# A change to a kernel

A Trainium2 kernel in Tile for eight cores. Each change is traced through the code before it is run; then its result is given, and at the end why.

## The inputs

From the reference program:

~~~python
D_MODEL = 2048
BATCH = 1
SEQ = 256
DEPTH = 1
D_FF = 5632
GLA_HEADS = 4
GLA_DK = 128
GLA_DV = 256
GLA_CHUNK = 64
GLA_GATE_RANK = 16
GLA_GATE_NORMALIZER = 16.0
MOBA_HEADS = 8
MOBA_HEAD_DIM = 128
MOBA_BLOCK = 256
MOBA_TOPK = 3
MOBA_QUERY_CHUNK = 16
ALIBI_MAX_BIAS = 8.0
NORM_EPS = 1e-6
GLA_QK_WIDTH = GLA_HEADS * GLA_DK
GLA_V_WIDTH = GLA_HEADS * GLA_DV
MOBA_WIDTH = MOBA_HEADS * MOBA_HEAD_DIM
MIX_WIDTH = GLA_V_WIDTH + MOBA_WIDTH
IN_SIZES = (GLA_QK_WIDTH, GLA_QK_WIDTH, GLA_V_WIDTH, GLA_V_WIDTH, GLA_GATE_RANK, MOBA_WIDTH, MOBA_WIDTH, MOBA_WIDTH)
IN_WIDTH = 2 * GLA_QK_WIDTH + 2 * GLA_V_WIDTH + GLA_GATE_RANK + 3 * MOBA_WIDTH
kernel_name = "hybrid_gla_moba_macaron_layer"
_drawn_inputs = setup_float32
def setup_float32(seed: int = 0) -> dict:
    key = jax.random.key(0)
    ks = jax.random.split(key, 18)
    L = DEPTH
    def normal(k, shape, fan_in):
        return jax.random.normal(k, shape, jnp.float32) * (fan_in ** -0.5)
    def gain(k, shape):
        return 1.0 + 0.05 * jax.random.normal(k, shape, jnp.float32)
    return {
        "x": jax.random.normal(ks[0], (BATCH, SEQ, D_MODEL), jnp.float32),
        "ffn1_pre_norm": gain(ks[1], (L, D_MODEL)),
        "ffn1_w_gate": normal(ks[2], (L, D_MODEL, D_FF), D_MODEL),
        "ffn1_w_up": normal(ks[3], (L, D_MODEL, D_FF), D_MODEL),
        "ffn1_w_down": normal(ks[4], (L, D_FF, D_MODEL), D_FF),
        "ffn1_post_norm": gain(ks[5], (L, D_MODEL)),
        "mix_pre_norm": gain(ks[6], (L, D_MODEL)),
        "w_in": normal(ks[7], (L, D_MODEL, IN_WIDTH), D_MODEL),
        "gla_w_decay_up": normal(ks[8], (L, GLA_GATE_RANK, GLA_QK_WIDTH), GLA_GATE_RANK),
        "gla_b_decay": 0.05 * jax.random.normal(ks[9], (L, GLA_QK_WIDTH), jnp.float32),
        "gla_out_norm": gain(ks[10], (L, GLA_DV)),
        "w_out": normal(ks[11], (L, MIX_WIDTH, D_MODEL), MIX_WIDTH),
        "mix_post_norm": gain(ks[12], (L, D_MODEL)),
        "ffn2_pre_norm": gain(ks[13], (L, D_MODEL)),
        "ffn2_w_gate": normal(ks[14], (L, D_MODEL, D_FF), D_MODEL),
        "ffn2_w_up": normal(ks[15], (L, D_MODEL, D_FF), D_MODEL),
        "ffn2_w_down": normal(ks[16], (L, D_FF, D_MODEL), D_FF),
        "ffn2_post_norm": gain(ks[17], (L, D_MODEL)),
    }
def setup_float32(seed=0):
    import zlib
    import numpy as np
    out = dict(_drawn_inputs(seed))
    spreads = {}
    factors = {'gla_b_decay': 4.357, 'ffn2_post_norm': 3.577}
    for name, (base, spread) in spreads.items():
        noise = np.random.default_rng([zlib.crc32(name.encode()), seed]).standard_normal(out[name].shape)
        drawn = base * np.exp(spread * noise) if base else spread * noise
        out[name] = jnp.asarray(drawn.astype(out[name].dtype))
    for name, factor in factors.items():
        out[name] = (out[name] * factor).astype(out[name].dtype)
    return out
def setup_inputs():
    return {k: jnp.asarray(v).astype(jnp.bfloat16) for k, v in setup_float32(0).items()}
~~~

## The kernel

This version passes the check below.

~~~python
import contextlib
from collections import deque
import ml_dtypes
import numpy as np
import concourse.bass as bass
from concourse import mybir
from concourse.libnrt import PhysicalAddress
from concourse.replica_groups import get_dma_mask_from_physical, logical_to_physical_core_id
C8 = ("core_a", "core_b", "hbm")
BF = mybir.dt.bfloat16
F32 = mybir.dt.float32
AF = mybir.ActivationFunctionType
ALU = mybir.AluOpType
AX = mybir.AxisListType
GROUPS = [list(range(8))]
D = 2048
FF = 704
EPS = 1e-6
def input_shard_spec():
    return {
        "ffn1_w_gate": (None, None, C8),
        "ffn1_w_up": (None, None, C8),
        "ffn1_w_down": (None, C8, None),
        "ffn2_w_gate": (None, None, C8),
        "ffn2_w_up": (None, None, C8),
        "ffn2_w_down": (None, C8, None),
        "gla_w_decay_up": (None, None, ("core_a", "core_b")),
        "gla_b_decay": (None, ("core_a", "core_b")),
        "gla_out_norm": (None, "hbm"),
    }
def const_tables():
    t = np.arange(128)
    s = np.arange(256)
    da = np.where(t[:, None] >= s[None, :128], s[None, :128] - t[:, None], -1e30)
    db = np.where(t[:, None] + 128 >= s[None, :], s[None, :] - t[:, None] - 128, -1e30)
    f32 = np.concatenate(
        [
            da,
            db,
            (t[:, None] <= t[None, :]) / 16.0,
            (t[:, None] <= t[None, :]) * 1.0,
            (t[:, None] // 8 == t[None, :] // 8) * 1.0,
        ],
        axis=1,
    ).astype(np.float32)
    small = np.concatenate(
        [np.eye(128), (t[:, None] % 16 == np.arange(16)[None, :]) * 1.0], axis=1
    ).astype(ml_dtypes.bfloat16)
    core = np.zeros((8, 128, 16), np.float32)
    for c in range(8):
        core[c, :, 0] = 2.0 ** (-(c + 1))
        core[c, :, 1] = 128.0 ** -0.5 if c % 2 == 0 else 1.0
        core[c, :, 8 + 2 * (c // 2)] = 1.0
        core[c, :, 8 + 2 * (c // 2) + 1] = 1.0
    return f32, small, core.reshape(8 * 128, 16)
def kernel(tc, ins, outs):
    nc = tc.nc
    f32_np, small_np, core_np = const_tables()
    ftab = nc.inline_tensor(f32_np, name="ftab")
    stab = nc.inline_tensor(small_np, name="stab")
    ctab = nc.inline_tensor(core_np, name="ctab")
    pid = nc.sync.partition_id()
    vpid = nc.vector.partition_id()
    spid = nc.scalar.partition_id()
    out2d = outs[0][0]
    with contextlib.ExitStack() as es:
        nc.scalar.preload_act_table_set("natural_log_exp_and_others")
        cp = es.enter_context(tc.sbuf_pool(name="const", bufs=1))
        wp = es.enter_context(tc.sbuf_pool(name="weights", bufs=1))
        sp = es.enter_context(tc.sbuf_pool(name="acts", bufs=1))
        tp = es.enter_context(tc.sbuf_pool(name="tmp", bufs=2))
        pgu = es.enter_context(tc.psum_pool(name="pgu", bufs=2))
        pdn = es.enter_context(tc.psum_pool(name="pdn", bufs=4))
        psm = es.enter_context(tc.psum_pool(name="psm", bufs=2))
        xsb = sp.tile([128, 2, D], BF, name="xsb")
        xin = ins["x"][0].rearrange("(h p) d -> p h d", p=128)
        nc.sync.dma_start(out=xsb[:, 0, :], in_=xin[:, 0, :])
        small = cp.tile([128, 144], BF, name="small")
        nc.scalar.dma_start(out=small[:], in_=stab[:, :])
        idb = small[:, 0:128]
        sel = small[:, 128:144]
        norms_bf = cp.tile([128, 6, 16], BF, name="norms_bf")
        NORMS = ["ffn1_pre_norm", "ffn1_post_norm", "mix_pre_norm", "mix_post_norm", "ffn2_pre_norm", "ffn2_post_norm"]
        nc.scalar.dma_start(out=norms_bf[:, 0, :], in_=ins[NORMS[0]][0].rearrange("(p k) -> p k", p=128))
        nc.sync.dma_start(out=xsb[:, 1, :], in_=xin[:, 1, :])
        fcon = cp.tile([128, f32_np.shape[1]], F32, name="fcon")
        DA = fcon[:, 0:128]
        DB = fcon[:, 128:384]
        UT = fcon[:, 384:512]
        CM = fcon[:, 512:640]
        TM = fcon[:, 640:768]
        ccon = cp.tile([128, 16], F32, name="ccon")
        pending = deque()
        last = [None]
        clock = [0.0]
        dma_t = [36.5]
        hold = [0]
        popped = [0]
        sent = [None, None]
        def start(us, out, in_, now):
            if now:
                nc.sync.dma_start(out=out, in_=in_)
            else:
                pending.append((us, out, in_))
        def flush(n):
            for _ in range(n):
                us, out, in_ = pending.popleft()
                popped[0] += 1
                nc.sync.dma_start(out=out, in_=in_)
        def after(inst, other, why):
            tc.add_manual_dep(
                inst.ins,
                other.ins.name,
                mybir.DependencyInfo(mybir.DependencyClass.Sync, mybir.DependencyReason.DATA),
                reason=why,
            )
        def pop():
            us, out, in_ = pending.popleft()
            popped[0] += 1
            d = nc.sync.dma_start(out=out, in_=in_)
            after(d, last[0], "pace")
            if sent[0] is not None:
                after(d, sent[0], "queue")
            sent[0], sent[1] = sent[1], d
            dma_t[0] = max(dma_t[0], clock[0]) + us
        def pump():
            while pending and hold[0] == 0 and dma_t[0] < clock[0] + 1.0:
                pop()
        def need(left):
            while len(pending) > left:
                pop()
        def need_win():
            while pending and popped[0] < tail:
                pop()
        def load_ffn(pre, now):
            g3 = ins[pre + "_w_gate"][0].rearrange("(p k) n -> p k n", p=128)
            u3 = ins[pre + "_w_up"][0].rearrange("(p k) n -> p k n", p=128)
            wd = ins[pre + "_w_down"][0]
            tx = wp.tile([128, 16, 768], BF, name="tx")
            ty = wp.tile([128, 16, 640], BF, name="ty")
            for a, b in ((0, 8), (8, 16)):
                start(2.0, tx[:, a:b, 0:320], g3[:, a:b, 0:320], now)
            for a, b in ((0, 8), (8, 16)):
                start(1.6, ty[:, a:b, 0:256], u3[:, a:b, 0:256], now)
            for a in range(0, 16, 4):
                start(1.2, ty[:, a : a + 4, 256:640], g3[:, a : a + 4, 320:704], now)
                start(1.4, tx[:, a : a + 4, 320:768], u3[:, a : a + 4, 256:704], now)
            wds = []
            for c in range(5):
                w = wp.tile([128, D], BF, name=f"wd{c}")
                r0 = c * 128 + (64 if c >= 2 else 0)
                start(1.6, w[:], wd[r0 : r0 + 128, :], now)
                wds.append(w)
            w = wp.tile([128, 1024], BF, name="wd5")
            start(0.4, w[0:64, :], wd[256:320, 0:1024], now)
            start(0.4, w[64:128, :], wd[256:320, 1024:2048], now)
            wds.append(w)
            return tx, ty, wds
        W1 = load_ffn("ffn1", True)
        for i in range(1, 6):
            nc.sync.dma_start(out=norms_bf[:, i, :], in_=ins[NORMS[i]][0].rearrange("(p k) -> p k", p=128))
        nc.sync.dma_start(out=fcon[:], in_=ftab[:, :])
        nc.sync.dma_start(out=ccon[:], in_=ctab[bass.ds(pid * 128, 128), :])
        SLOPE = ccon[:, 0:1]
        PSC = ccon[:, 1:2]
        PMASK = ccon[:, 8:16]
        wdb = cp.tile([32, 128], BF, name="wdb")
        nc.sync.dma_start(out=wdb[0:16, :], in_=ins["gla_w_decay_up"][0])
        nc.sync.dma_start(out=wdb[16:17, :], in_=ins["gla_b_decay"][:, :])
        gnb = cp.tile([128, 128], BF, name="gnb")
        nc.sync.dma_start(out=gnb[:], in_=ins["gla_out_norm"][0:1, :].to_broadcast([128, 128]))
        w_in = ins["w_in"][0]
        win = wp.tile([128, 16, 784], BF, name="win")
        wo = wp.tile([128, 2, D], BF, name="wo")
        hd = pid // 2
        par = pid % 2
        def load_win(us, dst, off, n, a, b):
            src = w_in[:, off : off + n] if isinstance(off, int) else w_in[:, bass.ds(off, n)]
            start(us, win[:, a:b, dst : dst + n], src.rearrange("(p k) n -> p k n", p=128)[:, a:b, :], False)
        WT2, WF1, WT1, WF2 = 0, 144, 272, 528
        load_win(0.5, 128, 3072, 16, 0, 16)
        for a in (0, 8):
            load_win(1.5, 0, pid * 128 + 5136, 128, a, a + 8)
        for a in (0, 8):
            load_win(1.5, WF1, par * 512 + hd * 128, 128, a, a + 8)
        for a in (0, 8):
            load_win(1.6, WT1, par * 1024 + hd * 256 + 1024, 256, a, a + 8)
        for a in (0, 8):
            load_win(1.6, WF2, par * 1024 + hd * 256 + 3088, 256, a, a + 8)
        flush(4)
        wtok_bf = cp.tile([128, 3, 256], BF, name="wtok_bf")
        for i, nm in enumerate(NORMS[1::2]):
            nc.sync.dma_start(
                out=wtok_bf[:, i, :],
                in_=ins[nm][0].rearrange("(j c) -> j c", c=256).unsqueeze(0).to_broadcast([16, 8, 256]),
            )
        xtok = cp.tile([128, 2, 256], BF, name="xtok")
        for h in range(2):
            nc.sync.dma_start(
                out=xtok[:, h, :],
                in_=ins["x"][0, bass.ds(pid * 16 + h * 128, 16), :].rearrange("t (j c) -> (t j) c", c=256),
            )
        tail = len(pending)
        start(1.6, wo[:, 0, :], ins["w_out"][0, bass.ds(pid * 128, 128), :], False)
        start(1.6, wo[:, 1, :], ins["w_out"][0, bass.ds(pid * 128 + 1024, 128), :], False)
        onesf = cp.tile([128, 128], F32, name="onesf")
        nc.gpsimd.memset(onesf[:], 1.0)
        epst = cp.tile([128, 1], F32, name="epst")
        nc.gpsimd.memset(epst[:], EPS)
        lnh = cp.tile([128, 1], F32, name="lnh")
        nc.gpsimd.memset(lnh[:], float(np.log(0.5)))
        def rsqrt(out, in_, n, mul=1.0):
            nc.scalar.activation(out, in_, AF.Ln, bias=epst[:], scale=1.0 / n)
            nc.scalar.activation(out, out, AF.Exp, scale=-0.5, bias=0.0 if mul == 1.0 else lnh[:])
        nw = cp.tile([128, 6, 16], F32, name="nw")
        nc.scalar.copy(nw[:, 0, :], norms_bf[:, 0, :])
        def nwb(i):
            return nw[:, i, :].unsqueeze(2).to_broadcast([128, 16, 16])
        class PE:
            @staticmethod
            def matmul(*a, **kw):
                last[0] = nc.tensor.matmul(*a, **kw)
            @staticmethod
            def transpose(*a, **kw):
                last[0] = nc.tensor.transpose(*a, **kw)
        done = {}
        streams = []
        def spawn(prio, gen):
            streams.append([prio, 0.0, None, gen])
            streams.sort(key=lambda e: e[0])
        def run():
            while streams:
                pump()
                best = None
                for e in streams:
                    if e[2] is not None:
                        if e[2] not in done:
                            continue
                        e[1], e[2] = max(e[1], done[e[2]]), None
                    if e[1] <= clock[0]:
                        best = e
                        break
                if best is None:
                    clock[0] = min(e[1] for e in streams if e[2] is None)
                    continue
                try:
                    kind, val = next(best[3])
                except StopIteration:
                    streams.remove(best)
                    continue
                if kind == "c":
                    clock[0] += val
                elif kind == "w":
                    best[1] = clock[0] + val
                else:
                    best[2] = val
        xT = sp.tile([128, 16, 256], BF, name="xT")
        selq = cp.tile([128, 8, 128], BF, name="selq")
        nc.gpsimd.memset(selq[:], 0.0)
        for j in range(8):
            nc.gpsimd.tensor_copy(selq[:, j, j::8], sel)
        htok = [xtok[:, h, :] for h in range(2)]
        hres = [sp.tile([128, 16, 16], F32, name=f"hres{h}") for h in range(2)]
        rbc1 = sp.tile([128, 256], F32, name="rbc1")
        rcol1 = [sp.tile([128, 1], F32, name=f"rcol1_{h}") for h in range(2)]
        def startup():
            ssqs = []
            yield ("w", 3.9)
            for h in range(2):
                for g in range(4):
                    if h == 0 or g >= 2:
                        pt = pdn.tile([128, 4, 128], BF, name="dn")
                    else:
                        pt = psm.tile([128, 4, 128], BF, name="sm")
                    for k in range(4):
                        PE.transpose(pt[:, k, :], xsb[:, h, g * 4 + k :: 16], idb)
                    c = h * 128
                    if (h, g) in ((0, 1), (1, 1), (1, 3)):
                        for k in range(4):
                            nc.scalar.mul(xT[:, g * 4 + k, c : c + 128], pt[:, k, :], nw[:, 0, g * 4 + k : g * 4 + k + 1])
                        nc.scalar.copy(hres[h][:, g * 4 : g * 4 + 4, :], pt[:, :, bass.ds(spid * 16, 16)])
                    else:
                        nc.vector.tensor_tensor(
                            xT[:, g * 4 : g * 4 + 4, c : c + 128],
                            pt[:],
                            nw[:, 0, g * 4 : g * 4 + 4].unsqueeze(2).to_broadcast([128, 4, 128]),
                            op=ALU.mult,
                        )
                        nc.vector.tensor_copy(hres[h][:, g * 4 : g * 4 + 4, :], pt[:, :, bass.ds(vpid * 16, 16)])
                    yield ("c", 0.45)
            done["xT"] = clock[0] + 1.0
            for h in range(2):
                ssq = tp.tile([128, 1], F32, name="xssq")
                junk = tp.tile([128, D], BF, name="src")
                nc.scalar.activation(junk[:], xsb[:, h, :], AF.Square, accum_out=ssq[:])
                ssqs.append(ssq)
            for h in range(2):
                rsqrt(rcol1[h][:], ssqs[h][:], D)
            yield ("w", 4.0)
            for h in range(2):
                dg = tp.tile([128, 128], F32, name="dg")
                nc.vector.tensor_scalar(dg[:], idb, ssqs[h][:], None, op0=ALU.mult)
                pb = psm.tile([128, 128], F32, name="sm")
                PE.matmul(pb[:], lhsT=onesf[:], rhs=dg[:], start=True, stop=True)
                rsqrt(rbc1[:, h * 128 : h * 128 + 128], pb[:], D)
                yield ("c", 0.3)
            for i, sc in enumerate([1.0, 0.5, 1.0, 1.0, 1.0, 0.5]):
                if i:
                    nc.scalar.mul(nw[:, i, :], norms_bf[:, i, :], sc)
            nc.scalar.copy(gnw[:], gnb[:])
            done["rbc1"] = clock[0]
        def gu_weight(W, b, which, k):
            tx, ty, _ = W
            if b == 5:
                return tx[:, k, 256:384]
            if b < 2:
                return (tx if which == 0 else ty)[:, k, b * 128 : b * 128 + 128]
            if which == 0:
                return ty[:, k, b * 128 : b * 128 + 128]
            return tx[:, k, 128 + b * 128 : 256 + b * 128]
        def gu_evac(p, b, n, rbc, aT, col):
            if b < 5:
                g, u, m = p[:, 0, :], p[:, 1, :], 128
            else:
                g, u, m = p[0:64, 0, :], p[64:128, 0, :], 64
            t1 = tp.tile([128, n], F32, name="t1")
            nc.vector.tensor_tensor(t1[0:m, :], g, rbc[0:m, :], op=ALU.mult)
            gm = tp.tile([128, n], F32, name="gm")
            nc.vector.tensor_tensor(gm[0:m, :], t1[0:m, :], u, op=ALU.mult)
            e = tp.tile([128, n], F32, name="e")
            nc.scalar.activation(e[0:m, :], t1[0:m, :], AF.Exp, scale=-1.0)
            nc.vector.tensor_scalar(e[0:m, :], e[0:m, :], 1.0, None, op0=ALU.add)
            nc.vector.reciprocal(e[0:m, :], e[0:m, :])
            nc.vector.tensor_tensor(aT[0:m, b, col : col + n], gm[0:m, :], e[0:m, :], op=ALU.mult)
            if b == 5:
                nc.vector.tensor_tensor(aT[64:128, b, col : col + n], gm[0:m, :], e[0:m, :], op=ALU.mult)
        def gu_block(W, b, rhs, n, rbc, aT, col):
            p = pgu.tile([128, 2, n], F32, name="gu")
            for which in range(2 if b < 5 else 1):
                for k in range(16):
                    PE.matmul(p[:, which, :], lhsT=gu_weight(W, b, which, k), rhs=rhs(k), start=k == 0, stop=k == 15)
                yield ("c", 16 * n / 1950.0)
            gu_evac(p, b, n, rbc(), aT, col)
        def down(W, aT, col, rcol, src, early=0):
            wds = W[2]
            ps = [pdn.tile([128, 512], F32, name="dn") for _ in range(4)]
            def mm(c, i):
                PE.matmul(
                    ps[i][:], lhsT=aT[:, c, col : col + 128], rhs=wds[c][:, i * 512 : i * 512 + 512], start=c == 0, stop=False
                )
            for c in range(early):
                for i in range(4):
                    mm(c, i)
                yield ("c", 4 * 512 / 1950.0)
            for j in range(2):
                for c in range(early, 5):
                    mm(c, j)
                    mm(c, j + 2)
                    yield ("c", 2 * 512 / 1950.0)
                for i in (j, j + 2):
                    r0 = 64 * (i // 2)
                    PE.matmul(
                        ps[i][:],
                        lhsT=aT[r0 : r0 + 64, 5, col : col + 128],
                        rhs=wds[5][r0 : r0 + 64, j * 512 : j * 512 + 512],
                        start=False,
                        stop=True,
                    )
                nc.vector.tensor_scalar(src[:, j * 512 : j * 512 + 512], ps[j][:], rcol[:], None, op0=ALU.mult)
                nc.scalar.activation(src[:, j * 512 + 1024 : j * 512 + 1536], ps[j + 2][:], AF.Copy, scale=rcol[:])
                yield ("c", 0.35)
        nex = [0]
        def exchange_rs(src):
            nex[0] += 1
            rv = sp.tile([128, D], BF, name="rv", bufs=2)
            with tc.collective(replica_groups=GROUPS, shared_outs=[rv[:]], sems=1, stream=f"rs{nex[0]}") as cc:
                inc = cc.remote_dma_broadcast_einops(
                    rv[:], src[:], remote_sem=cc.sems[0], rearrange="R (S a) c -> S (R a) c"
                )
                cc.wait_inc(cc.sems[0], inc, acquire=[rv[:]])
            return rv
        def exchange_ag(pay, n, h):
            nex[0] += 1
            ag = sp.tile([128, 8, n], F32, name=f"ag_h{h}")
            with tc.collective(replica_groups=GROUPS, shared_outs=[ag[:]], sems=1, stream=f"ag{nex[0]}") as cc:
                inc = cc.remote_dma_broadcast_einops(ag[:], pay, remote_sem=cc.sems[0], repeat="R p c -> S p R c")
                cc.wait_inc(cc.sems[0], inc, acquire=[ag[:]])
            return ag
        def colsum(dst, sq):
            nc.vector.tensor_reduce(dst, sq.rearrange("p k a -> p a k"), axis=AX.X, op=ALU.add)
        def token_norm(rv, h, i, out):
            pr = psm.tile([128, 256], F32, name="sm")
            for j in range(8):
                PE.matmul(pr[:], lhsT=selq[:, j, :], rhs=rv[:, j * 256 : j * 256 + 256], start=j == 0, stop=j == 7)
            yield ("c", 1.05)
            sq = tp.tile([128, 256], F32, name="sq")
            cs = tp.tile([128, 1], F32, name="cst")
            nc.scalar.activation(sq[:], pr[:], AF.Square, accum_out=cs[:])
            fw = tp.tile([128, 256], F32, name="fw")
            nc.vector.tensor_tensor(fw[:], pr[:], wtok_bf[:, i, :], op=ALU.mult)
            yield ("w", 0.6)
            pn = psm.tile([128, 1], F32, name="sm")
            PE.matmul(pn[:], lhsT=TM, rhs=cs[:], start=True, stop=True)
            r = tp.tile([128, 1], F32, name="rt")
            rsqrt(r[:], pn[:], D, 1.0 if i == 1 else 0.5)
            nc.vector.scalar_tensor_tensor(out, fw[:], r[:], htok[h], op0=ALU.mult, op1=ALU.add)
        def keep_tokens(rv, h, i):
            ht = sp.tile([128, 256], F32, name=f"htok{h}", bufs=2)
            yield from token_norm(rv, h, i, ht[:])
            htok[h] = ht[:]
        def reduce_norm(src, h, ipost, ipre, key, res):
            rv = exchange_rs(src)
            yield ("w", 3.3)
            if ipre is None:
                pay = tp.tile([128, 128], F32, name="payf")
                yield from token_norm(rv, h, 2, pay[:].bitcast(BF))
                yield ("w", 1.0)
                res[h] = exchange_ag(pay[:], 128, h)
                done[key] = clock[0] + 3.0
                return
            hr = hres[h]
            pr = psm.tile([128, 16, 16], F32, name="sm")
            for k in range(16):
                PE.matmul(pr[:, k, :], lhsT=rv[:, k::16], rhs=sel, start=True, stop=True)
            yield ("c", 0.95)
            sq = tp.tile([128, 16, 16], F32, name="sq")
            nc.scalar.activation(sq[:], pr[:], AF.Square)
            cs = tp.tile([128, 16], F32, name="cs")
            colsum(cs[:], sq[:])
            fw = tp.tile([128, 16, 16], F32, name="fw")
            nc.vector.tensor_tensor(fw[:], pr[:], nwb(ipost), op=ALU.mult)
            yield ("w", 1.0)
            pn = psm.tile([128, 16], F32, name="sm")
            PE.matmul(pn[:], lhsT=onesf[:], rhs=cs[:], start=True, stop=True)
            r = tp.tile([128, 16], F32, name="r")
            rsqrt(r[:], pn[:], D)
            nc.vector.tensor_tensor(fw[:], fw[:], r[:].unsqueeze(1).to_broadcast([128, 16, 16]), op=ALU.mult)
            nc.vector.tensor_tensor(hr[:], fw[:], hr[:], op=ALU.add)
            pay = tp.tile([128, 16, 9], F32, name="pay")
            pv = pay[:].rearrange("p a k -> p (a k)")
            pb = pv.bitcast(BF).rearrange("p (a k) -> p k a", k=18)
            sq2 = tp.tile([128, 16, 16], F32, name="sq")
            nc.scalar.activation(sq2[:], hr[:], AF.Square)
            nc.vector.tensor_tensor(pb[:, 0:16, :], hr[:], nwb(ipre), op=ALU.mult)
            colsum(pay[:, :, 8], sq2[:])
            yield ("w", 1.8)
            res[h] = exchange_ag(pv, 144, h)
            done[key] = clock[0] + 3.0
            yield from keep_tokens(rv, h, ipost // 2)
        def stats(ag):
            sst = tp.tile([128, 128], F32, name="sst")
            nc.vector.tensor_copy(sst[:], ag[:].rearrange("p r c -> p (r c)")[:, 8::9])
            flat = sst[:]
            p1 = psm.tile([128, 128], F32, name="sm")
            PE.matmul(p1[:], lhsT=onesf[:], rhs=flat, start=True, stop=True)
            rbc = tp.tile([128, 128], F32, name="rbc")
            rsqrt(rbc[:], p1[:], D)
            p2 = psm.tile([128, 1], F32, name="sm")
            PE.matmul(p2[:], lhsT=flat, rhs=onesf[:, 0:1], start=True, stop=True)
            rcol = tp.tile([128, 1], F32, name="rcol")
            rsqrt(rcol[:], p2[:], D)
            return rbc, rcol
        def ag_rhs(ag):
            v = ag[:].rearrange("p r c -> p (r c)").bitcast(BF)
            return lambda k: v[:, k::18]
        aT = sp.tile([128, 6, 256], BF, name="aT")
        NB2 = 3
        ag1 = [None, None]
        ag2 = [None, None]
        agf = [None, None]
        def ffn1():
            yield ("until", "xT")
            ps = [pgu.tile([128, 2, 256], F32, name="gu") for _ in range(2)]
            for which in range(2):
                for b, k0, k1 in ((0, 0, 8), (1, 0, 8), (0, 8, 16), (1, 8, 16)) if which == 0 else ((0, 0, 16), (1, 0, 16)):
                    for k in range(k0, k1):
                        PE.matmul(
                            ps[b][:, which, :],
                            lhsT=gu_weight(W1, b, which, k),
                            rhs=xT[:, k, :],
                            start=k == 0,
                            stop=k == 15,
                        )
                    yield ("c", (k1 - k0) * 0.131)
                    if which == 1:
                        if b == 0:
                            yield ("until", "rbc1")
                        gu_evac(ps[b], b, 256, rbc1[:], aT, 0)
            for b in range(2, NB2):
                yield from gu_block(W1, b, lambda k: xT[:, k, :], 256, lambda: rbc1[:], aT, 0)
            for h in range(2):
                c = h * 128
                for b in range(NB2, 6):
                    yield from gu_block(
                        W1, b, lambda k: xT[:, k, c : c + 128], 128, lambda: rbc1[:, c : c + 128], aT, c
                    )
                src = tp.tile([128, D], BF, name="src")
                yield from down(W1, aT, c, rcol1[h], src, early=4 if h == 0 else 0)
                spawn(1 + h, reduce_norm(src, h, 1, 2, f"ag1_{h}", ag1))
            W2[0] = load_ffn("ffn2", False)
        glrT = sp.tile([32, 2, 128], BF, name="glrT")
        nc.gpsimd.memset(glrT[:], 1.0)
        ATm = sp.tile([128, 3, 128], BF, name="ATm")
        nc.gpsimd.memset(ATm[:], 0.0)
        gnw = cp.tile([128, 128], F32, name="gnw")
        gv = [sp.tile([128, 128], BF, name=f"gv{h}") for h in range(2)]
        mv = [sp.tile([128, 128], BF, name=f"mv{h}") for h in range(2)]
        mkT = sp.tile([128, 256], BF, name="mkT")
        kxA = sp.tile([128, 128], BF, name="kxA")
        oTs = [sp.tile([128, 2, 128], BF, name=f"oT{h}") for h in range(2)]
        sc = 128.0 ** -0.5
        def fblock(rhs, o):
            p = pgu.tile([128, 128], F32, name="gu")
            for k in range(16):
                PE.matmul(p[:], lhsT=win[:, k, o : o + 128], rhs=rhs(k), start=k == 0, stop=k == 15)
            return p
        vpar = vpid % 2
        W2 = [None]
        def pair_exchange(h, which, snd, n):
            rcv = sp.tile([128, n], BF, name=f"rcv{which}{h}")
            with tc.collective(replica_groups=GROUPS, shared_outs=[rcv[:]], sems=1, stream=f"pair{which}{h}") as cc:
                for arm in tc.SwitchCoreId([mybir.EngineType.Pool], n=128):
                    here = arm.pa.phys
                    there = logical_to_physical_core_id(arm.logical ^ 1, arm.node_id_4, trn_type="TRN2")
                    pa = PhysicalAddress.from_phys(there)
                    cc.remote_dma(
                        rcv[:],
                        snd[:],
                        remote_sem=cc.sems[0],
                        pid=pa.pnc,
                        routing_id=arm.pa.rid,
                        dma_engine_mask=get_dma_mask_from_physical(here, there),
                    )
                cc.wait_inc(cc.sems[0], 16, acquire=[rcv[:]])
            return rcv
        def mixer(h):
            yield ("until", f"ag1_{h}")
            ag = ag1[h]
            rhs = ag_rhs(ag)
            if h == 0:
                need_win()
            ysb = tp.tile([128, 2, 3, 128], BF, name="ysb")
            snd = tp.tile([128, 3, 128], BF, name="snd")
            pt2 = pdn.tile([128, 144], F32, name="dn")
            for k in range(16):
                PE.matmul(pt2[:], lhsT=rhs(k), rhs=win[:, k, WT2 : WT2 + 144], start=k == 0, stop=k == 15)
            rbc, rcol = stats(ag)
            yield ("c", 1.6)
            glr = tp.tile([128, 16], BF, name="glr")
            nc.vector.tensor_scalar(glr[:], pt2[:, 128:144], rcol[:], None, op0=ALU.mult)
            gt = {}
            spawn(3 + h, gla(h, glr, gt))
            nc.vector.tensor_scalar(mv[h][:], pt2[:, 0:128], rcol[:], None, op0=ALU.mult)
            pf1 = fblock(rhs, WF1)
            nc.vector.scalar_tensor_tensor(snd[:, 0, :], pf1[:], PSC, rbc[:], op0=ALU.mult, op1=ALU.mult)
            yield ("c", 1.05)
            pt1 = pdn.tile([128, 2, 128], F32, name="dn")
            for k in range(16):
                PE.matmul(
                    pt1[:].rearrange("p a b -> p (a b)"),
                    lhsT=rhs(k),
                    rhs=win[:, k, WT1 : WT1 + 256],
                    start=k == 0,
                    stop=k == 15,
                )
            nc.vector.tensor_scalar(snd[:, 1, :], pt1[:, bass.ds(1 - vpar, 1), :], rcol[:], None, op0=ALU.mult)
            rcv1 = pair_exchange(h, "a", snd[:, 0:2, :].rearrange("p a b -> p (a b)"), 256)
            nc.vector.tensor_scalar(ysb[:, bass.ds(vpar, 1), 1, :], pt1[:, bass.ds(vpar, 1), :], rcol[:], None, op0=ALU.mult)
            nc.vector.tensor_copy(ysb[:, bass.ds(vpar, 1), 0, :], snd[:, 0, :])
            yield ("c", 2.1)
            spawn(3 + h, gla_in(h, gt, ysb, rcv1))
            pf2 = pgu.tile([128, 2, 128], F32, name="gu")
            for i in range(2):
                for k in range(16):
                    PE.matmul(
                        pf2[:, i, :],
                        lhsT=win[:, k, WF2 + i * 128 : WF2 + i * 128 + 128],
                        rhs=rhs(k),
                        start=k == 0,
                        stop=k == 15,
                    )
            nc.vector.scalar_tensor_tensor(
                snd[:, 2, :], pf2[:, bass.ds(1 - vpar, 1), :], PSC, rbc[:], op0=ALU.mult, op1=ALU.mult
            )
            rcv2 = pair_exchange(h, "b", snd[:, 2, :], 128)
            nc.vector.scalar_tensor_tensor(
                ysb[:, bass.ds(vpar, 1), 2, :], pf2[:, bass.ds(vpar, 1), :], PSC, rbc[:], op0=ALU.mult, op1=ALU.mult
            )
            yield ("c", 2.1)
            spawn(5 + h, moba(h, ysb, rcv2))
            yield ("until", f"moba{h}")
            yield ("until", f"gla{h}")
            oT = oTs[h]
            src = tp.tile([128, D], BF, name="src")
            for j in range(4):
                p = pdn.tile([128, 512], F32, name="dn")
                for i in (1, 0):
                    PE.matmul(
                        p[:], lhsT=oT[:, i, :], rhs=wo[:, i, j * 512 : j * 512 + 512], start=i == 1, stop=i == 0
                    )
                if j % 2 == 0:
                    nc.vector.tensor_copy(src[:, j * 512 : j * 512 + 512], p[:])
                else:
                    nc.scalar.copy(src[:, j * 512 : j * 512 + 512], p[:])
                yield ("c", 0.52)
            spawn(1 + h, reduce_norm(src, h, 3, 4, f"ag2_{h}", ag2))
        def gla_in(h, gt, ysb, rcv):
            yield ("w", 1.3)
            nc.vector.tensor_copy(ysb[:, bass.ds(1 - vpar, 1), 0:2, :].rearrange("p o a b -> p (o a b)"), rcv[:])
            gt["qs"], gt["ks"] = ysb[:, 0, 0, :], ysb[:, 1, 0, :]
            done[f"qk{h}"] = clock[0] + 0.2
            yield ("w", 0.3)
            nc.scalar.copy(gv[h][:], ysb[:, 0, 1, :])
            gsrc = ysb[:, 1, 1, :]
            ge = tp.tile([128, 128], F32, name="ge")
            nc.scalar.activation(ge[:], gsrc, AF.Exp, scale=-1.0)
            nc.vector.tensor_scalar(ge[:], ge[:], 1.0, None, op0=ALU.add)
            nc.vector.reciprocal(ge[:], ge[:])
            gw = tp.tile([128, 128], F32, name="gw")
            nc.vector.tensor_tensor(gw[:], gsrc, gnw[:], op=ALU.mult)
            nc.vector.tensor_tensor(gw[:], gw[:], ge[:], op=ALU.mult)
            gt["gw"] = gw
        def gla(h, glr, gt):
            yield ("w", 0.3)
            pg = psm.tile([16, 128], BF, name="sm")
            PE.transpose(pg[:], glr[:], idb)
            nc.vector.tensor_copy(glrT[0:16, h, :], pg[:])
            yield ("w", 0.5)
            pz = psm.tile([128, 128], F32, name="sm")
            PE.matmul(pz[:], lhsT=glrT[0:17, h, :], rhs=wdb[0:17, :], start=True, stop=True)
            az = tp.tile([128, 128], F32, name="az")
            nc.scalar.activation(az[:], pz[:], AF.Abs)
            nc.scalar.activation(az[:], az[:], AF.Exp, scale=-1.0)
            nc.scalar.activation(az[:], az[:], AF.Ln, bias=1.0)
            la = tp.tile([128, 128], F32, name="la")
            nc.vector.scalar_tensor_tensor(la[:], pz[:], 0.0, az[:], op0=ALU.min, op1=ALU.subtract)
            yield ("w", 1.8)
            pG = psm.tile([128, 128], F32, name="sm")
            PE.matmul(pG[:], lhsT=la[:], rhs=UT, start=True, stop=True)
            G = tp.tile([128, 128], F32, name="G")
            nc.vector.tensor_copy(G[:], pG[:])
            nG = tp.tile([128, 2], F32, name="nG")
            nc.vector.tensor_scalar(nG[:], G[:, 31:128:64], -1.0, None, op0=ALU.mult)
            eq = tp.tile([128, 128], F32, name="eq")
            ek = tp.tile([128, 192], F32, name="ek")
            ex = tp.tile([128, 128], F32, name="ex")
            for c in range(2):
                nc.scalar.activation(eq[:, c * 64 : c * 64 + 64], G[:, c * 64 : c * 64 + 64], AF.Exp, bias=nG[:, c : c + 1])
            nc.scalar.activation(ek[:, 0:64], G[:, 0:64], AF.Exp, bias=G[:, 31:32], scale=-1.0)
            nc.scalar.activation(ek[:, 64:192], G[:], AF.Exp, bias=G[:, 95:96], scale=-1.0)
            if h == 0:
                nc.scalar.activation(ex[:], G[:], AF.Exp, bias=G[:, 127:128], scale=-1.0)
            else:
                nc.scalar.activation(ex[:], G[:], AF.Exp)
            yield ("w", 2.0)
            yield ("until", f"qk{h}")
            qs, ks = gt["qs"], gt["ks"]
            qe = tp.tile([128, 128], BF, name="qe")
            nc.vector.tensor_tensor(qe[:], qs, eq[:], op=ALU.mult)
            kd = tp.tile([128, 192], BF, name="kd")
            nc.vector.tensor_tensor(kd[:, 0:64], gt["ks"][:, 0:64], ek[:, 0:64], op=ALU.mult)
            nc.vector.tensor_tensor(kd[:, 64:192], ks, ek[:, 64:192], op=ALU.mult)
            qx = tp.tile([128, 128], BF, name="qx")
            if h == 0:
                nc.vector.tensor_tensor(kxA[:], ks, ex[:], op=ALU.mult)
            else:
                nc.vector.tensor_tensor(qx[:], qs, ex[:], op=ALU.mult)
            yield ("w", 0.9)
            pA = psm.tile([128, 128], F32, name="sm")
            PE.matmul(pA[0:64, 0:64], lhsT=kd[:, 0:64], rhs=qe[:, 0:64], start=True, stop=True)
            PE.matmul(pA[:, 64:128], lhsT=kd[:, 64:192], rhs=qe[:, 64:128], start=True, stop=True)
            nc.vector.tensor_tensor(ATm[0:64, h, 0:64], pA[0:64, 0:64], CM[0:64, 0:64], op=ALU.mult)
            nc.vector.tensor_tensor(ATm[:, h, 64:128], pA[:, 64:128], CM[:, 64:128], op=ALU.mult)
            if h == 1:
                pX = psm.tile([128, 128], F32, name="sm")
                PE.matmul(pX[:], lhsT=kxA[:], rhs=qx[:], start=True, stop=True)
                nc.scalar.copy(ATm[:, 2, :], pX[:])
            yield ("c", 0.2)
            yield ("w", 0.8)
            po = psm.tile([128, 128], F32, name="sm")
            if h == 0:
                PE.matmul(po[:], lhsT=ATm[:, 0, :], rhs=gv[0][:], start=True, stop=True)
            else:
                PE.matmul(po[:], lhsT=ATm[:, 2, :], rhs=gv[0][:], start=True, stop=False)
                PE.matmul(po[:], lhsT=ATm[:, 1, :], rhs=gv[1][:], start=False, stop=True)
            osq = tp.tile([128, 128], F32, name="osq")
            oss = tp.tile([128, 1], F32, name="oss")
            nc.scalar.activation(osq[:], po[:], AF.Square, accum_out=oss[:])
            osb = tp.tile([128, 128], F32, name="osb")
            nc.vector.tensor_tensor(osb[:], po[:], gt["gw"][:], op=ALU.mult)
            t8 = sp.tile([128, 8], F32, name=f"t8_{h}")
            with tc.collective(replica_groups=GROUPS, shared_outs=[t8[:]], sems=1, stream=f"t8_{h}") as cc:
                inc = cc.remote_dma_broadcast_einops(t8[:], oss[:], remote_sem=cc.sems[0], repeat="R p c -> S p (R c)")
                cc.wait_inc(cc.sems[0], inc, acquire=[t8[:]])
            yield ("w", 4.0)
            pr8 = tp.tile([128, 8], F32, name="pr8")
            prs = tp.tile([128, 1], F32, name="prs")
            nc.vector.scalar_tensor_tensor(pr8[:], t8[:], 1.0, PMASK, op0=ALU.mult, op1=ALU.mult, accum_out=prs[:])
            rr = tp.tile([128, 1], F32, name="rr")
            rsqrt(rr[:], prs[:], 256)
            og = tp.tile([128, 128], BF, name="og")
            nc.vector.tensor_scalar(og[:], osb[:], rr[:], None, op0=ALU.mult)
            yield ("w", 0.5)
            poT = psm.tile([128, 128], BF, name="sm")
            PE.transpose(poT[:], og[:], idb)
            nc.vector.tensor_copy(oTs[h][:, 0, :], poT[:])
            done[f"gla{h}"] = clock[0] + 0.4
        def moba(h, ysb, rcv):
            yield ("w", 1.6)
            nc.vector.tensor_copy(ysb[:, bass.ds(1 - vpar, 1), 2, :], rcv[:])
            mq = ysb[:, 0, 2, :]
            nc.vector.tensor_copy(mkT[:, h * 128 : h * 128 + 128], ysb[:, 1, 2, :])
            yield ("w", 0.5)
            ns = 128 * (h + 1)
            pS = pdn.tile([128, 256], F32, name="dn")
            PE.matmul(pS[:, 0:ns], lhsT=mq, rhs=mkT[:, 0:ns], start=True, stop=True)
            L = tp.tile([128, 256], F32, name="L")
            nc.vector.scalar_tensor_tensor(
                L[:, 0:ns], DA if h == 0 else DB, SLOPE, pS[:, 0:ns], op0=ALU.mult, op1=ALU.add
            )
            nmx = tp.tile([128, 1], F32, name="nmx")
            nc.vector.tensor_reduce(nmx[:], L[:, 0:ns], axis=AX.X, op=ALU.max, negate=True)
            P = tp.tile([128, 256], F32, name="P")
            psu = tp.tile([128, 1], F32, name="psu")
            nc.scalar.activation(P[:, 0:ns], L[:, 0:ns], AF.Exp, bias=nmx[:], accum_out=psu[:])
            rsu = tp.tile([128, 1], F32, name="rsu")
            nc.vector.reciprocal(rsu[:], psu[:])
            Pb = tp.tile([128, 256], BF, name="Pb")
            nc.vector.tensor_scalar(Pb[:, 0:ns], P[:, 0:ns], rsu[:], None, op0=ALU.mult)
            yield ("w", 2.0)
            pPT = pdn.tile([128, 2, 128], BF, name="dn")
            for i in range(h + 1):
                PE.transpose(pPT[:, i, :], Pb[:, i * 128 : i * 128 + 128], idb)
            PT = tp.tile([128, 2, 128], BF, name="PT")
            nc.vector.tensor_copy(PT[:, 0 : h + 1, :], pPT[:, 0 : h + 1, :])
            yield ("w", 0.5)
            pom = pdn.tile([128, 128], F32, name="dn")
            for i in range(h + 1):
                PE.matmul(pom[:], lhsT=mv[i][:], rhs=PT[:, i, :], start=i == 0, stop=i == h)
            nc.scalar.copy(oTs[h][:, 1, :], pom[:])
            done[f"moba{h}"] = clock[0] + 0.4
        aT2 = sp.tile([128, 6, 256], BF, name="aT")
        def ffn2(h):
            yield ("until", f"ag2_{h}")
            if h == 0:
                need(0)
            ag = ag2[h]
            rbc, rcol = stats(ag)
            yield ("c", 0.4)
            for b in range(6):
                yield from gu_block(W2[0], b, ag_rhs(ag), 128, lambda: rbc[:], aT2, h * 128)
            src = tp.tile([128, D], BF, name="src")
            yield from down(W2[0], aT2, h * 128, rcol, src)
            spawn(1 + h, reduce_norm(src, h, 5, None, f"agf_{h}", agf))
            yield ("until", f"agf_{h}")
            nc.sync.dma_start(
                out=out2d[h * 128 : h * 128 + 128, :].rearrange("(r t) (j c) -> (t j) r c", t=16, c=256),
                in_=agf[h][:].bitcast(BF),
            )
        spawn(0, startup())
        spawn(10, ffn1())
        spawn(11, mixer(0))
        spawn(12, mixer(1))
        spawn(13, ffn2(0))
        spawn(14, ffn2(1))
        if True:
            run()
~~~

## The check

Each version is built for the chip and then run in the instruction-level simulator with its race detector on. The run must end, and the outputs must be finite and agree with the reference within bounds. A version can fail by a data race, a semaphore race, a deadlock, NaN or inf, wrong values, a read of memory that it has not written, or a refusal by the build. The simulator fills memory that was never written with NaN and refuses most reads of bytes that still belong to an earlier tile. Tile gives a tile its slot at its first write; tiles of one tag take their slots in the order in which the code first writes them, while other ready work may be reordered; a deadlock over slots is found when the kernel is built.

## Change 1, to the kernel above

~~~diff
--- before.py
+++ after.py
@@ -159,16 +159,7 @@
         W1 = load_ffn("ffn1", True)
         for i in range(1, 6):
             nc.sync.dma_start(out=norms_bf[:, i, :], in_=ins[NORMS[i]][0].rearrange("(p k) -> p k", p=128))
-        nc.sync.dma_start(out=fcon[:], in_=ftab[:, :])
-        nc.sync.dma_start(out=ccon[:], in_=ctab[bass.ds(pid * 128, 128), :])
-        SLOPE = ccon[:, 0:1]
-        PSC = ccon[:, 1:2]
-        PMASK = ccon[:, 8:16]
-        wdb = cp.tile([32, 128], BF, name="wdb")
-        nc.sync.dma_start(out=wdb[0:16, :], in_=ins["gla_w_decay_up"][0])
-        nc.sync.dma_start(out=wdb[16:17, :], in_=ins["gla_b_decay"][:, :])
         gnb = cp.tile([128, 128], BF, name="gnb")
-        nc.sync.dma_start(out=gnb[:], in_=ins["gla_out_norm"][0:1, :].to_broadcast([128, 128]))
         w_in = ins["w_in"][0]
         win = wp.tile([128, 16, 784], BF, name="win")
         wo = wp.tile([128, 2, D], BF, name="wo")
@@ -178,6 +169,30 @@
             src = w_in[:, off : off + n] if isinstance(off, int) else w_in[:, bass.ds(off, n)]
             start(us, win[:, a:b, dst : dst + n], src.rearrange("(p k) n -> p k n", p=128)[:, a:b, :], False)
         WT2, WF1, WT1, WF2 = 0, 144, 272, 528
+        start(0.06, ccon[:], ctab[bass.ds(pid * 128, 128), :], False)
+        wdb = cp.tile([32, 128], BF, name="wdb")
+        start(0.02, wdb[0:16, :], ins["gla_w_decay_up"][0], False)
+        start(0.02, wdb[16:17, :], ins["gla_b_decay"][:, :], False)
+        start(0.18, gnb[:], ins["gla_out_norm"][0:1, :].to_broadcast([128, 128]), False)
+        wtok_bf = cp.tile([128, 3, 256], BF, name="wtok_bf")
+        xtok = cp.tile([128, 2, 256], BF, name="xtok")
+        load_consts = (
+            [(0.96, fcon[:], ftab[:, :])]
+            + [
+                (0.2, wtok_bf[:, i, :], ins[nm][0].rearrange("(j c) -> j c", c=256).unsqueeze(0).to_broadcast([16, 8, 256]))
+                for i, nm in enumerate(NORMS[1::2])
+            ]
+            + [
+                (
+                    0.2,
+                    xtok[:, h, :],
+                    ins["x"][0, bass.ds(pid * 16 + h * 128, 16), :].rearrange("t (j c) -> (t j) c", c=256),
+                )
+                for h in range(2)
+            ]
+        )
+        SLOPE = ccon[:, 0:1]
+        PSC = ccon[:, 1:2]
         load_win(0.5, 128, 3072, 16, 0, 16)
         for a in (0, 8):
             load_win(1.5, 0, pid * 128 + 5136, 128, a, a + 8)
@@ -185,22 +200,11 @@
             load_win(1.5, WF1, par * 512 + hd * 128, 128, a, a + 8)
         for a in (0, 8):
             load_win(1.6, WT1, par * 1024 + hd * 256 + 1024, 256, a, a + 8)
+        pending.extend(load_consts)
         for a in (0, 8):
             load_win(1.6, WF2, par * 1024 + hd * 256 + 3088, 256, a, a + 8)
-        flush(4)
-        wtok_bf = cp.tile([128, 3, 256], BF, name="wtok_bf")
-        for i, nm in enumerate(NORMS[1::2]):
-            nc.sync.dma_start(
-                out=wtok_bf[:, i, :],
-                in_=ins[nm][0].rearrange("(j c) -> j c", c=256).unsqueeze(0).to_broadcast([16, 8, 256]),
-            )
-        xtok = cp.tile([128, 2, 256], BF, name="xtok")
-        for h in range(2):
-            nc.sync.dma_start(
-                out=xtok[:, h, :],
-                in_=ins["x"][0, bass.ds(pid * 16 + h * 128, 16), :].rearrange("t (j c) -> (t j) c", c=256),
-            )
         tail = len(pending)
+        flush(6)
         start(1.6, wo[:, 0, :], ins["w_out"][0, bass.ds(pid * 128, 128), :], False)
         start(1.6, wo[:, 1, :], ins["w_out"][0, bass.ds(pid * 128 + 1024, 128), :], False)
         onesf = cp.tile([128, 128], F32, name="onesf")
@@ -329,8 +333,8 @@
             nc.vector.tensor_tensor(gm[0:m, :], t1[0:m, :], u, op=ALU.mult)
             e = tp.tile([128, n], F32, name="e")
             nc.scalar.activation(e[0:m, :], t1[0:m, :], AF.Exp, scale=-1.0)
-            nc.vector.tensor_scalar(e[0:m, :], e[0:m, :], 1.0, None, op0=ALU.add)
-            nc.vector.reciprocal(e[0:m, :], e[0:m, :])
+            nc.scalar.activation(e[0:m, :], e[0:m, :], AF.Ln, bias=1.0)
+            nc.scalar.activation(e[0:m, :], e[0:m, :], AF.Exp, scale=-1.0)
             nc.vector.tensor_tensor(aT[0:m, b, col : col + n], gm[0:m, :], e[0:m, :], op=ALU.mult)
             if b == 5:
                 nc.vector.tensor_tensor(aT[64:128, b, col : col + n], gm[0:m, :], e[0:m, :], op=ALU.mult)
@@ -406,6 +410,7 @@
             nc.vector.scalar_tensor_tensor(out, fw[:], r[:], htok[h], op0=ALU.mult, op1=ALU.add)
         def keep_tokens(rv, h, i):
             ht = sp.tile([128, 256], F32, name=f"htok{h}", bufs=2)
+            need_win()
             yield from token_norm(rv, h, i, ht[:])
             htok[h] = ht[:]
         def reduce_norm(src, h, ipost, ipre, key, res):
@@ -516,8 +521,8 @@
             return p
         vpar = vpid % 2
         W2 = [None]
-        def pair_exchange(h, which, snd, n):
-            rcv = sp.tile([128, n], BF, name=f"rcv{which}{h}")
+        def pair_exchange(h, which, snd, n, dt=BF):
+            rcv = sp.tile([128, n], dt, name=f"rcv{which}{h}")
             with tc.collective(replica_groups=GROUPS, shared_outs=[rcv[:]], sems=1, stream=f"pair{which}{h}") as cc:
                 for arm in tc.SwitchCoreId([mybir.EngineType.Pool], n=128):
                     here = arm.pa.phys
@@ -525,13 +530,13 @@
                     pa = PhysicalAddress.from_phys(there)
                     cc.remote_dma(
                         rcv[:],
-                        snd[:],
+                        snd,
                         remote_sem=cc.sems[0],
                         pid=pa.pnc,
                         routing_id=arm.pa.rid,
                         dma_engine_mask=get_dma_mask_from_physical(here, there),
                     )
-                cc.wait_inc(cc.sems[0], 16, acquire=[rcv[:]])
+                cc.wait_inc(cc.sems[0], 16, acquire=[rcv[:]], expected_ns=2200)
             return rcv
         def mixer(h):
             yield ("until", f"ag1_{h}")
@@ -614,8 +619,8 @@
             gsrc = ysb[:, 1, 1, :]
             ge = tp.tile([128, 128], F32, name="ge")
             nc.scalar.activation(ge[:], gsrc, AF.Exp, scale=-1.0)
-            nc.vector.tensor_scalar(ge[:], ge[:], 1.0, None, op0=ALU.add)
-            nc.vector.reciprocal(ge[:], ge[:])
+            nc.scalar.activation(ge[:], ge[:], AF.Ln, bias=1.0)
+            nc.scalar.activation(ge[:], ge[:], AF.Exp, scale=-1.0)
             gw = tp.tile([128, 128], F32, name="gw")
             nc.vector.tensor_tensor(gw[:], gsrc, gnw[:], op=ALU.mult)
             nc.vector.tensor_tensor(gw[:], gw[:], ge[:], op=ALU.mult)
@@ -688,14 +693,10 @@
             nc.scalar.activation(osq[:], po[:], AF.Square, accum_out=oss[:])
             osb = tp.tile([128, 128], F32, name="osb")
             nc.vector.tensor_tensor(osb[:], po[:], gt["gw"][:], op=ALU.mult)
-            t8 = sp.tile([128, 8], F32, name=f"t8_{h}")
-            with tc.collective(replica_groups=GROUPS, shared_outs=[t8[:]], sems=1, stream=f"t8_{h}") as cc:
-                inc = cc.remote_dma_broadcast_einops(t8[:], oss[:], remote_sem=cc.sems[0], repeat="R p c -> S p (R c)")
-                cc.wait_inc(cc.sems[0], inc, acquire=[t8[:]])
-            yield ("w", 4.0)
-            pr8 = tp.tile([128, 8], F32, name="pr8")
+            ors = pair_exchange(h, "s", oss[:], 1, F32)
+            yield ("w", 2.8)
             prs = tp.tile([128, 1], F32, name="prs")
-            nc.vector.scalar_tensor_tensor(pr8[:], t8[:], 1.0, PMASK, op0=ALU.mult, op1=ALU.mult, accum_out=prs[:])
+            nc.vector.tensor_tensor(prs[:], ors[:], oss[:], op=ALU.add)
             rr = tp.tile([128, 1], F32, name="rr")
             rsqrt(rr[:], prs[:], 256)
             og = tp.tile([128, 128], BF, name="og")
~~~

### Trace

1. Hunks in order.
 - Hunk 1: the early sync loads of `fcon`, `ccon`, `wdb` and `gnb` go, and so does `PMASK`.
 - Hunk 2: `ccon`, two `wdb` pieces and `gnb` enter `pending`; `load_consts` lists `fcon`, three `wtok_bf` rows and two `xtok` halves.
 - Hunk 3: `pending.extend(load_consts)` before the WF2 loads; `tail` is taken before `flush(6)`.
 - Hunk 4: `gu_evac` sigmoid becomes Ln(1+e), then Exp(-.), on ScalarE.
 - Hunk 5: `need_win()` in `keep_tokens`.
 - Hunks 6 and 7: `pair_exchange` gains `dt`, passes `snd` unindexed, and adds `expected_ns`.
 - Hunk 8: the gate `ge` gets the same sigmoid form.
 - Hunk 9: the eight-core `t8` broadcast becomes a pair exchange of `oss`, tags `rcvs0`/`rcvs1`, streams `pairs0`/`pairs1`.

2. Queue contents. `load_ffn("ffn1", True)` puts nothing in `pending`. The order is: `ccon` (1), `wdb[0:16]` (2), `wdb[16:17]` (3), `gnb` (4), win 3072 (5), win WT2 a=0 (6), a=8 (7), WF1 (8, 9), WT1 (10, 11), `fcon` (12), `wtok_bf` (13 to 15), `xtok` (16, 17), WF2 (18, 19). So `tail` = 19. `flush(6)` issues items 1 to 6 and leaves `popped[0]` = 6. Each list element is a triple, matching `us, out, in_ = pending.popleft()`.

3. Is `gnb` written before `nc.scalar.copy(gnw[:], gnb[:])` in `startup`? Item 4 is issued by `flush(6)`, before `run()`. `wdb` and `ccon` go out in the same flush, so `PSC`, `SLOPE` and `wdb[0:17]` have writers in program order. `wdb` rows 17 to 31 are never read.

4. Is `fcon` written before its first reader? The readers are `TM` in `token_norm`, `UT` and `CM` in `gla`, and `DA`/`DB` in `moba`. `gla` and `moba` of half 0 are spawned after `if h == 0: need_win()` in `mixer(0)`. `mixer(1)` has lower priority and could start early only if `ag1_1` were done before `ag1_0`; half 1's exchange is spawned a whole half later. `token_norm` is first entered through `keep_tokens`, which now calls `need_win()` before it. That loop runs until `popped[0]` = 19, covering items 12 to 17, so `fcon`, `wtok_bf` and `xtok` are all issued. The second caller, `ipre is None`, runs after `need(0)` in `ffn2(0)`.

5. The old `tail` was 9 - 4 = 5 while `popped` counted the 4 flushed, so the old `need_win` demanded little. The new count is taken before the flush, so it agrees with `popped`.

6. Does the longer list push `wo` past its reader? `need_win` does not cover `wo`; only `pump` does. Items 7 to 19 sum to 1.5 + 3.0 + 3.2 + 0.96 + 0.6 + 0.4 + 3.2 = 12.86, so from 36.5 `dma_t` reaches about 49.4. The two `wo` pops come near clock 48.4 and 50. The model clock at the end of `ffn1`: about 8.5 startup, 8.4 for blocks 0 and 1, 4.2 for block 2, 2 × 11.2 for the halves, about 44 plus the interleaved norm work. `mixer(0)` then spends 1.6 + 1.05 + 2.1 + 2.1, and waits for `gla0`, whose tail alone holds waits of 2.8 and 0.5. The `wo` matmuls therefore come past 55. The margin is about five units, enough even if `need_win` raises `dma_t` by a few units.

7. Can the paced DMAs form a cycle? `pop` adds edges from `last[0]`, a PE instruction already traced, and from `sent[0]`, an earlier DMA. All edges point back in program order. The `need_win` in `keep_tokens` cannot reach the ffn2 weights, which wait for W1's `tx`/`ty` slots: they are queued behind `wo`, items 20 and 21. `fcon`, `wtok_bf` and `xtok` each have their own tag in a bufs=1 pool, with no earlier tile to wait for.

8. Sigmoid. exp(-ln(1+e^-t)) equals 1/(1+e^-t). Both gates are normalised projections of order one, so e^-t stays far from overflow and Ln sees at least 1. `AF.Ln, bias=1.0` is already used on `az`, so that operand form builds. The preloaded `natural_log_exp_and_others` set holds exp and ln; the Trainium skill says so. In-place same-engine reads after writes get their waits from Tile. The reads of `e` with m = 64 keep the rows written.

9. `snd` unindexed: the callers pass `snd[:, 0:2, :].rearrange(...)`, `snd[:, 2, :]` and `oss[:]`, all access patterns. Shapes are 256, 128 and 1 columns against `rcv` of [128, n]; dtypes are BF, BF and F32, matching `oss`. No cast arises.

10. Removed collective and its wait. The `t8` wait with `acquire=[t8[:]]` went along with its only reader, `pr8`. The new reader `prs` takes `ors[:]`, acquired by `wait_inc(cc.sems[0], 16, acquire=[rcv[:]])`, and `oss[:]`, written by the Square's `accum_out`. Could the count 16 mix increments? Each call opens its own `tc.collective` with sems=1 and a unique stream name.

11. Are the two halves the right ones? Head is `hd = pid // 2`, and `gla_out_norm` and the value columns split by parity after the exchange. The old `PMASK` summed columns 2*(c//2) and the next, that is, core c and c^1. The new sum is own plus `arm.logical ^ 1`: the same two terms. Division by 256 in `rsqrt` stays.

12. Slots: `oss` and `osb` in `tmp` have bufs=2 and two uses, so holding `oss` across the wait blocks nobody. `rcvs0` and `rcvs1` have their own slots in `acts`, so the partner's write hits no earlier tile. All cores trace the collectives in one order. `expected_ns` is a builder argument whose definition is not printed; its text shows no sync effect.

13. Weighing. Every moved load has a writer before its first reader, no cycle appears, and the arithmetic matches. The riskiest new access is `lhsT=TM` on the deferred `fcon`, closed by `need_win()` in `keep_tokens` together with `tail` = 19. A smaller residual risk is `wo`, ordered only by the clock model, and the unseen keyword. The forecast is a pass.

Verdict before the run: it passes the check (chance of passing: 85 in 100).

### Result

The version passed the check.

## Why change 1 passed

A near version read memory that it had not written, or went out of bounds:

~~~text
concourse.bass_interp.WorkerFailure: Worker process crashed during simulation: 1 (exit code 1), 2 (exit code 1), 3 (exit code 1), 4 (exit code 1), 5 (exit code 1), 6 (exit code 1), 7 (exit code 1), 8 (exit code 1)
Worker 1 raised RuntimeError: Attempt to read data for sbuf tensor wtok_bf_167 (id: 23) accessed memory that's uninitialized
(The other workers' errors are in this exception's `raised`, and on stderr.)
~~~

From that version to this one:

~~~diff
--- before.py
+++ after.py
@@ -411,4 +411,5 @@
         def keep_tokens(rv, h, i):
             ht = sp.tile([128, 256], F32, name=f"htok{h}", bufs=2)
+            need_win()
             yield from token_norm(rv, h, i, ht[:])
             htok[h] = ht[:]
~~~

The easiest place to break is `token_norm`, reached from `keep_tokens`. Its reads of `wtok_bf`, `TM` and `xtok` now depend on paced loads, whose writes enter the program only when popped from `pending`. In the earlier kernel, direct `nc.sync.dma_start` calls issued them before `run()`.

`keep_tokens` continues the priority-1 `reduce_norm` stream. It can therefore run before `mixer(0)`, priority 11, reaches its own `need_win()`. By the code's model clock, half 0 gets there near 42. By then about eleven entries have been popped: six by `flush(6)` and about five by `pump`, whose `dma_t` starts from 36.5. `fcon` is entry 12, `wtok_bf[:, 0, :]` entry 13, and `xtok` entries 16 and 17.

Without the added `need_win()`, the multiply `nc.vector.tensor_tensor(fw[:], pr[:], wtok_bf[:, i, :], op=ALU.mult)` is traced with no earlier write. The near run stops on `wtok_bf_167`, uninitialized; the message names no instruction, but that multiply is the only line that reads `wtok_bf`. The only differing line is the call. With it, the loop pops until `popped[0]` is 19, so all the constants have writers in front and Tile adds the waits.

The deciding rule comes from the code and the message: for a read such as this multiply's, the bytes of a tile must be written in program order before they are read.

On a chip. No chip run of this version is shown, and a pass in the simulator leaves that open.

The trace in hindsight. The forecast was right. Step 4 decided it, with the count of step 2: `token_norm` is first entered through `keep_tokens`, and 19 pops cover entries 12 to 17. Step 13 names the same protecting call. Recounting gives `tail` = 19, a pacing sum of 12.86 and `wo` pops near 48.4 and 50. 

The pass settles two open doubts for this build and simulator: `expected_ns` is accepted, and `wo` is written before its matmuls. Step 6 rested on estimated clock values, and step 12 on an unseen keyword definition.

To carry over. When direct loads are moved into a paced queue, find the earliest traced reader by stream priority and model clock, and check that a flush or a forced drain ahead of that reader pops far enough to issue each load it reads.
